# A change to a kernel

A Trainium2 kernel in Tile for eight cores. Each change is traced through the code before it is run; then its result is given, and at the end why.

## The inputs

From the reference program:

~~~python
D_MODEL = 1024
BATCH = 1
SEQ = 1024
DEPTH = 1
D_SSM = 1024
D_ATTN = 1024
D_MIX = D_SSM + D_ATTN
SSM_HEAD_DIM = 64
SSM_HEADS = D_SSM // SSM_HEAD_DIM
SSM_GROUPS = 2
SSM_HPG = SSM_HEADS // SSM_GROUPS
D_STATE = 128
D_CONV = 5
CHUNK = 128
CONV_CH = D_SSM + 2 * SSM_GROUPS * D_STATE
ATTN_HEAD_DIM = 64
ATTN_HEADS = D_ATTN // ATTN_HEAD_DIM
KV_HEADS = 4
Q_PER_KV = ATTN_HEADS // KV_HEADS
WINDOW = 128
BLK = 128
NUM_BUCKETS = 32
MAX_DISTANCE = 128
MAX_EXACT = 8
EPS = 1e-6
NEG_INF = -1e30
PROJ_SIZES = [
    D_SSM,
    CONV_CH,
    2 * SSM_HEADS,
    ATTN_HEADS * ATTN_HEAD_DIM,
    KV_HEADS * ATTN_HEAD_DIM,
    KV_HEADS * ATTN_HEAD_DIM,
    D_ATTN,
]
D_PROJ = int(sum(PROJ_SIZES))
PROJ_SPLITS = [int(s) for s in np.cumsum(PROJ_SIZES)[:-1]]
kernel_name = "hymba_ssd_swa_bidir_layer"
_drawn_inputs = setup_float32
def setup_float32(seed: int = 0) -> dict:
    key = jax.random.key(0)
    ks = jax.random.split(key, 16)
    f32 = jnp.float32
    x = jax.random.normal(ks[0], (BATCH, SEQ, D_MODEL), f32)
    norm_in_g = 1.0 + 0.02 * jax.random.normal(ks[1], (D_MODEL,), f32)
    w_in = jax.random.normal(ks[2], (D_MODEL, D_PROJ), f32) * D_MODEL ** -0.5
    conv_w = jax.random.normal(ks[3], (D_CONV, CONV_CH), f32) * D_CONV ** -0.5
    conv_b = 0.02 * jax.random.normal(ks[4], (CONV_CH,), f32)
    dt0 = jnp.exp(jax.random.uniform(ks[5], (2, SSM_HEADS), f32,
                                     math.log(1e-3), math.log(1e-1)))
    dt_bias = dt0 + jnp.log(-jnp.expm1(-dt0))
    a_log = jnp.log(jax.random.uniform(ks[6], (2, SSM_HEADS), f32, 1.0, 16.0))
    d_skip = 1.0 + 0.1 * jax.random.normal(ks[7], (SSM_HEADS,), f32)
    ssd_norm_g = 1.0 + 0.02 * jax.random.normal(ks[8], (D_SSM,), f32)
    rel_bias = 0.1 * jax.random.normal(ks[9], (NUM_BUCKETS, ATTN_HEADS), f32)
    sink = 0.5 * jax.random.normal(ks[10], (ATTN_HEADS,), f32)
    attn_norm_g = 1.0 + 0.02 * jax.random.normal(ks[11], (D_ATTN,), f32)
    w_out = jax.random.normal(ks[12], (DEPTH, D_MIX, D_MODEL), f32) * D_MIX ** -0.5
    final_norm_g = 1.0 + 0.02 * jax.random.normal(ks[13], (D_MODEL,), f32)
    return {"x": x, "norm_in_g": norm_in_g, "w_in": w_in, "conv_w": conv_w,
            "conv_b": conv_b, "dt_bias": dt_bias, "a_log": a_log, "d_skip": d_skip,
            "ssd_norm_g": ssd_norm_g, "rel_bias": rel_bias, "sink": sink,
            "attn_norm_g": attn_norm_g, "w_out": w_out, "final_norm_g": final_norm_g}
def setup_float32(seed=0):
    import zlib
    import numpy as np
    out = dict(_drawn_inputs(seed))
    spreads = {}
    factors = {'conv_b': 3.514,
     'ssd_norm_g': 6.181,
     'sink': 8.0,
     'attn_norm_g': 5.653,
     'final_norm_g': 2.738}
    for name, (base, spread) in spreads.items():
        noise = np.random.default_rng([zlib.crc32(name.encode()), seed]).standard_normal(out[name].shape)
        drawn = base * np.exp(spread * noise) if base else spread * noise
        out[name] = __import__('jax').numpy.asarray(drawn.astype(out[name].dtype))
    for name, factor in factors.items():
        out[name] = (out[name] * factor).astype(out[name].dtype)
    return out
def setup_inputs():
    return {k: jnp.asarray(v).astype(jnp.bfloat16) for k, v in setup_float32(0).items()}
~~~

## The kernel

This version passes the check below.

~~~python
import math
import numpy as np
import ml_dtypes
from concourse import mybir
import concourse.bass as bass
from concourse.replica_groups import get_cc_xor_peer_info
BF = mybir.dt.bfloat16
F32 = mybir.dt.float32
ACT = mybir.ActivationFunctionType
ALU = mybir.AluOpType
AX = mybir.AxisListType
ET = mybir.EngineType
GROUPS = [list(range(8))]
EPS = 1e-6
_dbg = None
def dump(name, ap):
    if _dbg is not None:
        _dbg(name, ap)
def input_shard_spec():
    return {"x": (None, ("core_a", "core_b", "hbm"), None)}
def _consts():
    t = np.arange(128)
    eye = np.eye(128)
    ule = (t[:, None] <= t[None, :]).astype(np.float32)
    uge = (t[:, None] >= t[None, :]).astype(np.float32)
    sgt = (t[:, None] > t[None, :]).astype(np.float32)
    slt = (t[:, None] < t[None, :]).astype(np.float32)
    ones = np.ones((128, 128), np.float32)
    j = np.arange(512)
    rel = j - 255
    half = 16
    n = np.abs(rel)
    nf = np.maximum(n, 1).astype(np.float32)
    large = 8 + (np.log(nf / np.float32(8)) / np.float32(math.log(16.0)) * np.float32(8)).astype(np.int32)
    large = np.minimum(large, half - 1)
    bucket = (rel > 0).astype(np.int32) * half + np.where(n < 8, n, large)
    oh = np.zeros((128, 512), np.float32)
    inw = n <= 128
    oh[bucket[inw], j[inw]] = 1.0
    oh[32, ~inw] = -1e30
    oh = np.concatenate([oh[:, 510::-1], oh[:, 511:]], axis=1)
    return np.concatenate([eye, ule, uge, sgt, slt, ones, oh], axis=1).astype(ml_dtypes.bfloat16)
def kernel(tc, ins, outs):
    nc = tc.nc
    out = outs[0]
    V, S, P, T = nc.vector, nc.scalar, nc.gpsimd, nc.tensor
    cst_d = nc.inline_tensor(_consts(), name="cst_tab")
    vd = nc.dram_tensor("vd_scratch", [16, 512], BF)
    x = ins["x"]
    w_in = ins["w_in"]
    w_out = ins["w_out"]
    def peer(logical, node, x):
        q = get_cc_xor_peer_info(logical, x, node_id_4=node)
        return dict(pid=q.peer_pid, routing_id=q.peer_routing_id, dma_engine_mask=q.peer_dma_mask)
    def ndma(logical, node, x):
        return bin(peer(logical, node, x)["dma_engine_mask"]).count("1")
    def ring_send(cc, recv, to_next, to_prev):
        for arm in tc.SwitchCoreId([ET.Pool], n=256):
            r = arm.logical % 8
            if r < 7:
                cc.remote_dma(to_next[0], to_next[1], remote_sem=recv, **peer(arm.logical, arm.node_id_4, r ^ (r + 1)))
            if r > 0:
                cc.remote_dma(to_prev[0], to_prev[1], remote_sem=recv, **peer(arm.logical, arm.node_id_4, r ^ (r - 1)))
    def ring_wait(cc, recv, acquire):
        for arm in tc.SwitchCoreId([ET.Pool], n=256):
            r = arm.logical % 8
            n = 0
            for o in (r - 1, r + 1):
                if 0 <= o < 8:
                    n += ndma(arm.logical ^ r ^ o, arm.node_id_4, r ^ o)
            cc.wait_inc(recv, n, acquire=acquire)
    with tc.sbuf_pool(name="sb", bufs=1) as sb, tc.psum_pool(name="ps", bufs=1) as ps, \
            tc.manual_schedule(engines={ET.PE, ET.DVE, ET.Activation, ET.Pool, ET.SP}):
        SHARE = {"gr0": "cwr", "gr1": "oht", "every": "dg", "Wo0": "Wbc", "Wo1": "Wxs0", "Wo2": "Wxs1", "Wo3": "Wq0", "Sf": "af", "Sb": "ab",
                 "snd2": "Wkv", "yd": "E", "oat": "xhn",
                 "mine": "xn1", "res": "Wz0", "fin": "Wz1", "car": "Wkv", "carb": "xhn2", "gfin": "xs", "gas": "xn1", "th0": "xpre", "th1": "Wq1"}
        def st(shape, dt, name):
            return sb.tile(shape, dt, name=name, tag=SHARE.get(name, name))
        def pa(name, shape=(128, 512), dt=F32):
            return ps.tile(list(shape), dt, name=name, tag="A", bufs=6)
        def pt(name, shape=(128, 1024), dt=BF):
            return ps.tile(list(shape), dt, name=name, tag="T", bufs=2)
        def evac(out_ap, in_ap, eng):
            if eng == "V":
                V.tensor_copy(out=out_ap, in_=in_ap)
            else:
                S.activation(out_ap, in_ap, ACT.Copy)
        def after(inst, dep, why):
            tc.add_manual_dep(inst.ins, dep.ins.name,
                              mybir.DependencyInfo(mybir.DependencyClass.Sync, mybir.DependencyReason.DATA), reason=why)
        chain = []
        def big(eng, **kw):
            d = eng.dma_start(**kw)
            if len(chain) >= 4:
                after(d, chain[-4], "load window")
            chain.append(d)
            return d
        def wload(name, c0, n):
            t = st([128, 8, n], BF, name)
            for hh in range(4):
                big(nc.sync, out=t[:, hh * 2:(hh + 1) * 2, :],
                    in_=w_in[hh * 256:(hh + 1) * 256, c0:c0 + n].rearrange("(k p) c -> p k c", p=128))
            return t
        cst = st([128, 768], BF, "cst")
        oht = st([33, 512], BF, "oht")
        rb = st([33, 16], BF, "rb")
        cwr = st([6, 1536], BF, "cwr")
        cbr = st([1, 1024], BF, "cbr")
        gin = st([8, 128], BF, "gin")
        gsm = st([16, 128], BF, "gsm")
        small = st([128, 96], BF, "small")
        cst32 = st([128, 4], F32, "cst32")
        P.memset(cst32[:, 0:1], EPS)
        P.memset(cst32[:, 1:2], 1.0)
        P.memset(cst32[:, 2:3], 4.0 * EPS)
        P.memset(cst32[:, 3:4], -0.5)
        NHALF = cst32[:, 3:4]
        P.memset(rb[:], 1.0)
        EPSC = cst32[:, 0:1]
        ONE32 = cst32[:, 1:2]
        xh = st([4, 1024], BF, "xh")
        V.memset(xh[:], 0.0)
        knb = st([128, 2, 512], BF, "knb")
        V.memset(knb[:], 0.0)
        X1 = st([128, 1024], BF, "x1")
        nc.sync.dma_start(out=X1[:], in_=x[0, :, :])
        nc.scalar.dma_start(out=gin[:], in_=ins["norm_in_g"][:].rearrange("(k p) -> k p", p=128))
        nc.sync.dma_start(out=cst[:], in_=cst_d[:, 0:768])
        nc.scalar.dma_start(out=cwr[0:5, :], in_=ins["conv_w"][:, :])
        nc.scalar.dma_start(out=cwr[5:6, :], in_=ins["conv_b"][:].unsqueeze(0))
        S.preload_act_table_set("natural_log_exp_and_others")
        I = cst[:, 0:128]
        ULE = cst[:, 128:256]
        UGE = cst[:, 256:384]
        SGT = cst[:, 384:512]
        SLT = cst[:, 512:640]
        ONES = cst[:, 640:768]
        Wbc = wload("Wbc", 2048, 544)
        nc.sync.dma_start(out=small[:, 32:64], in_=ins["a_log"][:, :].flatten().partition_broadcast(128))
        nc.sync.dma_start(out=small[:, 0:32], in_=ins["dt_bias"][:, :].flatten().partition_broadcast(128))
        Wkv = wload("Wkv", 3616, 512)
        nc.sync.dma_start(out=oht[:], in_=cst_d[0:33, 768:1280])
        nc.sync.dma_start(out=rb[0:32, :], in_=ins["rel_bias"][:, :])
        nc.sync.dma_start(out=cbr[:], in_=ins["conv_b"][0:1024].unsqueeze(0))
        Wxs = [wload("Wxs0", 1024, 512)]
        nc.sync.dma_start(out=small[:, 64:80], in_=ins["d_skip"][:].partition_broadcast(128))
        nc.sync.dma_start(out=small[:, 80:96], in_=ins["sink"][:].partition_broadcast(128))
        nc.sync.dma_start(out=gsm[0:8, :], in_=ins["ssd_norm_g"][:].rearrange("(k p) -> k p", p=128))
        nc.sync.dma_start(out=gsm[8:16, :], in_=ins["attn_norm_g"][:].rearrange("(k p) -> k p", p=128))
        Wxs.append(wload("Wxs1", 1536, 512))
        Wq = [wload("Wq0", 2592, 512)]
        biasT = st([128, 16, 384], BF, "biasT")
        kpad = st([128, 3, 4, 128], BF, "kpad")
        V.memset(kpad[:], 0.0)
        negA = st([128, 32], F32, "negA")
        def rstd_of(dst, ss, n):
            S.activation(dst, ss, ACT.Ln, scale=1.0 / n, bias=EPSC)
            S.activation(dst, dst, ACT.Exp, scale=-0.5)
        junk = st([128, 1024], BF, "junk")
        def normed(src, n, tag):
            ss = st([n, 1], F32, "ss" + tag)
            rs = st([n, 1], F32, "rs" + tag)
            S.activation(junk[0:n, :], src[:], ACT.Square, accum_out=ss[:])
            S.activation(rs[:], ss[:], ACT.Ln, scale=1.0 / 1024, bias=EPSC[0:n])
            S.activation(rs[:], rs[:], ACT.Exp, scale=-0.5)
            return rs
        ss1 = st([128, 2], F32, "ss1")
        rs1 = st([128, 1], F32, "rs1")
        S.activation(junk[:, 0:512], X1[:, 0:512], ACT.Square, accum_out=ss1[:, 0:1])
        V.tensor_tensor_reduce(out=junk[:, 512:1024], in0=X1[:, 512:1024], in1=X1[:, 512:1024], scale=1.0, scalar=0.0,
                               op0=ALU.mult, op1=ALU.add, accum_out=ss1[:, 1:2])
        V.tensor_scalar(out=ss1[:, 1:2], in0=ss1[:, 1:2], scalar1=1.0 / 1024, scalar2=EPS, op0=ALU.mult, op1=ALU.add)
        S.activation(rs1[:], ss1[:, 0:1], ACT.Ln, scale=1.0 / 1024, bias=ss1[:, 1:2])
        S.activation(rs1[:], rs1[:], ACT.Exp, scale=-0.5)
        xn1 = st([128, 1024], BF, "xn1")
        for i in range(2):
            V.tensor_scalar(out=xn1[:, i * 512:(i + 1) * 512], in0=X1[:, i * 512:(i + 1) * 512], scalar1=rs1[:], scalar2=None, op0=ALU.mult)
        warm = pa("warm")
        for i in range(2):
            T.matmul(warm[:], I, cst[:, 0:512], start=True, stop=True)
        gip = pa("gip", (128, 8))
        T.matmul(gip[:], gin[:], cst[0:8, 0:8], start=True, stop=True)
        gI = st([128, 8], F32, "gI")
        V.tensor_copy(out=gI[:], in_=gip[:])
        tp1 = pt("tpx1")
        for k in range(8):
            T.transpose(tp1[:, k * 128:(k + 1) * 128], xn1[:, k * 128:(k + 1) * 128], I)
        cps = pa("cps", (128, 72))
        for t in range(12):
            T.matmul(cps[:, t * 6:(t + 1) * 6], cwr[:, t * 128:(t + 1) * 128], cst[0:6, 0:6], start=True, stop=True)
        cw = st([128, 12, 6], F32, "cw")
        dg = st([128, 12, 5, 128], BF, "dg")
        def diag(t, eng):
            if eng == "P":
                P.tensor_tensor(out=dg[:, t, :, :], in0=I.unsqueeze(1).to_broadcast([128, 5, 128]),
                                in1=cw[:, t, 0:5].unsqueeze(2).to_broadcast([128, 5, 128]), op=ALU.mult)
                return
            for k in range(5):
                if eng == "V":
                    V.tensor_scalar(out=dg[:, t, k, :], in0=I, scalar1=cw[:, t, k:k + 1], scalar2=None, op0=ALU.mult)
                else:
                    S.activation(dg[:, t, k, :], I, ACT.Copy, scale=cw[:, t, k:k + 1])
        OWN = slice(2, 130)
        HAL = slice(0, 132)
        edge = st([128, 2], F32, "edge")
        for arm in tc.SwitchCoreId([ET.Pool], n=256):
            r = arm.logical % 8
            P.memset(edge[:, 0:1], 1e30 if r == 0 else 0.0)
            P.memset(edge[:, 1:2], 1e30 if r == 7 else 0.0)
        hT = st([128, 8, 132], BF, "hT")
        rcv = st([128, 8, 264], BF, "rcv")
        cm = tc.collective(replica_groups=GROUPS, shared_outs=[xh[:], knb[:], rcv[:]], sems=3)
        cc = cm.__enter__()
        xrecv, krecv, recv = cc.sems
        ring_send(cc, xrecv, (xh[0:2, :], X1[126:128, :]), (xh[2:4, :], X1[0:2, :]))
        ring_wait(cc, xrecv, [xh[:]])
        tpv = tp1[:].rearrange("p (k s) -> p k s", k=8)
        for k in (0, 4):
            V.tensor_tensor(out=hT[:, k:k + 4, 2:130], in0=tpv[:, k:k + 4, :], in1=gI[:, k:k + 4].unsqueeze(2).to_broadcast([128, 4, 128]), op=ALU.mult)
        V.tensor_copy(out=cw[:].rearrange("p a b -> p (a b)"), in_=cps[:])
        for t in (10, 11):
            diag(t, "P")
        xhn = st([4, 1024], BF, "xhn")
        rsh = normed(xh, 4, "h")
        V.tensor_scalar(out=xhn[:], in0=xh[:], scalar1=rsh[:], scalar2=None, op0=ALU.mult)
        S.activation(negA[:], small[:, 32:64], ACT.Exp)
        dps = pa("dps", (128, 32))
        for k in range(8):
            T.matmul(dps[:], hT[:, k, OWN], Wbc[:, k, 512:544], start=(k == 0), stop=(k == 7))
        tph = pt("tph", (128, 32))
        for k in range(8):
            T.transpose(tph[:, k * 4:(k + 1) * 4], xhn[:, k * 128:(k + 1) * 128], I[0:4, 0:4])
        tphv = tph[:].rearrange("p (k s) -> p k s", k=8)
        for c0, c1, d0 in ((0, 2, 0), (2, 4, 130)):
            V.tensor_tensor(out=hT[:, :, d0:d0 + 2], in0=tphv[:, :, c0:c1], in1=gI[:].unsqueeze(2).to_broadcast([128, 8, 2]), op=ALU.mult)
        u = st([128, 32], F32, "u")
        V.tensor_tensor(out=u[:], in0=dps[:], in1=small[:, 0:32], op=ALU.add)
        nu = st([128, 32], F32, "nu")
        V.scalar_tensor_tensor(out=nu[:], in0=u[:], scalar=-1.0, in1=u[:], op0=ALU.mult, op1=ALU.min)
        eu = st([128, 32], F32, "eu")
        S.activation(eu[:], nu[:], ACT.Exp)
        lu = st([128, 32], F32, "lu")
        S.activation(lu[:], eu[:], ACT.Ln, bias=ONE32)
        diag(8, "V")
        dt = st([128, 32], F32, "dt")
        V.scalar_tensor_tensor(out=dt[:], in0=u[:], scalar=0.0, in1=lu[:], op0=ALU.max, op1=ALU.add)
        a = st([128, 32], BF, "a")
        V.scalar_tensor_tensor(out=a[:], in0=dt[:], scalar=-1.0, in1=negA[:], op0=ALU.mult, op1=ALU.mult)
        xpre = st([128, 12, 132], BF, "xpre")
        def proj_pre(tiles, wt, c0, eng):
            pp = pa("pp_pre", (128, 3 * 132))
            n = len(tiles)
            for i, t in enumerate(tiles):
                for k in range(8):
                    T.matmul(pp[:, i * 132:(i + 1) * 132], wt[:, k, c0 + i * 128:c0 + (i + 1) * 128], hT[:, k, HAL],
                             start=(k == 0), stop=(k == 7))
            evac(xpre[:, tiles[0]:tiles[0] + n, :].rearrange("p a b -> p (a b)"), pp[:, 0:n * 132], eng)
        bc = st([128, 4, 128], BF, "bc")
        def conv_bc(i):
            pc = pa("pc", (128, 128))
            for k in range(5):
                T.matmul(pc[:], dg[:, 8 + i, k, :], xpre[:, 8 + i, k:k + 128], start=(k == 0), stop=(k == 4))
            S.activation(bc[:, i, :], pc[:], ACT.Silu, bias=cw[:, 8 + i, 5:6])
        xs = st([128, 1024], BF, "xs")
        def conv_xs(hf):
            pc = pa("pcx")
            T.matmul(pc[:], ONES[0:1, :], cbr[:, hf * 512:(hf + 1) * 512], start=True, stop=False)
            for t in range(4):
                for k in range(5):
                    T.matmul(pc[:, t * 128:(t + 1) * 128], xpre[:, hf * 4 + t, k:k + 128], dg[:, hf * 4 + t, k, :],
                             start=False, stop=(k == 4 and t == 3))
            S.activation(xs[:, hf * 512:(hf + 1) * 512], pc[:], ACT.Silu)
        proj_pre([8, 9], Wbc, 0, "V")
        diag(9, "V")
        proj_pre([10, 11], Wbc, 256, "V")
        cps2 = pa("cps2", (128, 96))
        T.matmul(cps2[:, 0:16], ULE, a[:, 0:16], start=True, stop=True)
        T.matmul(cps2[:, 16:32], UGE, a[:, 16:32], start=True, stop=True)
        T.matmul(cps2[:, 32:64], ONES, a[:], start=True, stop=True)
        T.matmul(cps2[:, 64:80], SGT, a[:, 0:16], start=True, stop=True)
        T.matmul(cps2[:, 80:96], SLT, a[:, 16:32], start=True, stop=True)
        kvs = st([128, 512], BF, "kvs")
        kp = pa("kp", (128, 256))
        for hf in range(2):
            for k in range(8):
                T.matmul(kp[:, hf * 128:(hf + 1) * 128], Wkv[:, k, hf * 128:(hf + 1) * 128], hT[:, k, OWN], start=(k == 0), stop=(k == 7))
        evac(kvs[:, 0:256], kp[:], "S")
        vp = pa("vp", (128, 256))
        for k in range(8):
            T.matmul(vp[:], hT[:, k, OWN], Wkv[:, k, 256:512], start=(k == 0), stop=(k == 7))
        evac(kvs[:, 256:512], vp[:], "S")
        diag(4, "V")
        for t in (0, 1, 2, 3):
            diag(t, "P")
        ring_send(cc, krecv, (knb[:, 0, :], kvs[:]), (knb[:, 1, :], kvs[:]))
        ecs = st([128, 96], F32, "ecs")
        S.activation(ecs[:], cps2[:], ACT.Exp)
        S.preload_act_table_set("silu_and_others")
        af = st([128, 16, 128], BF, "af")
        ab = st([128, 16, 128], BF, "ab")
        def bc128(o, c, m, q, eng):
            hs = slice(q * 8, (q + 1) * 8)
            eng.tensor_tensor(out=o[:, hs, :], in0=a[:, c + q * 8:c + (q + 1) * 8].unsqueeze(2).to_broadcast([128, 8, 128]),
                              in1=m.unsqueeze(1).to_broadcast([128, 8, 128]), op=ALU.mult)
        wd = st([128, 32], F32, "wd")
        bc128(ab, 16, UGE, 0, V)
        V.tensor_tensor(out=wd[:], in0=dt[:], in1=ecs[:, 64:96], op=ALU.mult)
        bc128(af, 0, ULE, 0, P)
        snd = st([128, 8, 264], BF, "snd")
        cdv = ecs[:, 32:64].rearrange("p (r d h) -> p d r h", r=2, d=8)
        shi = snd[:, :, 256:260].rearrange("p d (r h) -> p d r h", r=2)
        slo = snd[:, :, 260:264].rearrange("p d (r h) -> p d r h", r=2)
        P.tensor_copy(out=shi, in_=cdv)
        P.tensor_tensor(out=slo, in0=cdv, in1=shi, op=ALU.subtract)
        for t in (5, 6, 7):
            diag(t, "P")
        bc128(af, 0, ULE, 1, P)
        for i in range(4):
            conv_bc(i)
        vps = pa("vps", (16, 512))
        T.matmul(vps[:], rb[:], oht[:], start=True, stop=True)
        vsb = st([16, 512], BF, "vsb")
        V.tensor_scalar(out=vsb[:], in0=vps[:], scalar1=-1.0, scalar2=None, op0=ALU.mult)
        proj_pre([0, 1, 2], Wxs[0], 0, "V")
        proj_pre([3], Wxs[0], 384, "S")
        proj_pre([4, 5, 6], Wxs[1], 0, "V")
        proj_pre([7], Wxs[1], 384, "S")
        cbp = pa("cbp", (128, 256))
        for g in range(2):
            T.matmul(cbp[:, g * 128:(g + 1) * 128], bc[:, g, :], bc[:, 2 + g, :], start=True, stop=True)
        gps = pa("gps", (128, 16))
        T.matmul(gps[:], gsm[:], cst[0:16, 0:16], start=True, stop=True)
        gcol = st([128, 16], F32, "gcol")
        tpb = pt("tpb", (128, 256))
        for g in range(2):
            T.transpose(tpb[:, g * 128:(g + 1) * 128], bc[:, g, :], I)
        Bsn = st([128, 2, 128], BF, "Bsn")
        V.tensor_copy(out=Bsn[:].rearrange("p a b -> p (a b)"), in_=tpb[:])
        cbf = st([128, 2, 128], BF, "cbf")
        cbb = st([128, 2, 128], BF, "cbb")
        cbv = cbp[:].rearrange("p (g l) -> p g l", g=2)
        V.tensor_tensor(out=cbf[:], in0=cbv, in1=ULE.unsqueeze(1).to_broadcast([128, 2, 128]), op=ALU.mult)
        V.tensor_tensor(out=cbb[:], in0=cbv, in1=UGE.unsqueeze(1).to_broadcast([128, 2, 128]), op=ALU.mult)
        V.tensor_copy(out=gcol[:], in_=gps[:])
        conv_xs(0)
        conv_xs(1)
        nc.sync.dma_start(out=vd[:, :], in_=vsb[:])
        Wq.append(wload("Wq1", 3104, 512))
        for hh in range(4):
            big(nc.sync, out=biasT[:, hh * 4:(hh + 1) * 4, 0:384], in_=bass.AP(vd, hh * 4 * 512, [[1, 128], [512, 4], [1, 384]]))
        Wz = [wload(f"Wz{i}", 512 * i, 512) for i in range(2)]
        Wga = [wload(f"Wga{i}", 4128 + 512 * i, 512) for i in range(2)]
        xs3 = xs[:].rearrange("p (h d) -> p h d", h=16)
        Xf = st([128, 16, 64], BF, "Xf")
        Xb = st([128, 16, 64], BF, "Xb")
        xsD = st([128, 16, 64], BF, "xsD")
        Xfd = st([128, 16, 64], BF, "Xfd")
        Xbd = st([128, 16, 64], BF, "Xbd")
        def xmul(o, w, c, g, eng):
            hs = slice(g * 8, (g + 1) * 8)
            eng.tensor_tensor(out=o[:, hs, :], in0=xs3[:, hs, :],
                              in1=w[:, c + g * 8:c + (g + 1) * 8].unsqueeze(2).to_broadcast([128, 8, 64]), op=ALU.mult)
        def state(g):
            for di, Xd in ((0, Xfd), (1, Xbd)):
                sp = pa("sp")
                T.matmul(sp[:], Bsn[:, g, :], Xd[:, g * 8:(g + 1) * 8, :].rearrange("p a b -> p (a b)"), start=True, stop=True)
                evac(snd[:, g * 4:(g + 1) * 4, di * 128:(di + 1) * 128], sp[:].rearrange("p (d f) -> p d f", d=4), "VS"[di])
        xmul(Xfd, wd, 0, 0, V)
        xmul(Xbd, wd, 16, 0, V)
        state(0)
        zs = st([128, 1024], BF, "zs")
        gas = st([128, 1024], BF, "gas")
        xmul(Xfd, wd, 0, 1, V)
        xmul(Xbd, wd, 16, 1, V)
        bc128(ab, 16, UGE, 1, V)
        qT = st([128, 8, 128], BF, "qT")
        QP = {}
        def qproj(hf):
            QP[hf] = qp = pa("qp")
            for j in range(4):
                for k in range(8):
                    T.matmul(qp[:, j * 128:(j + 1) * 128], Wq[hf][:, k, j * 128:(j + 1) * 128], hT[:, k, OWN], start=(k == 0), stop=(k == 7))
        def q_evac(hf, engs):
            qv = QP[hf][:].rearrange("p (a m s) -> p a m s", a=2, m=2)
            for e in range(2):
                for aa in range(2):
                    o_ = qT[aa * 64:(aa + 1) * 64, hf * 4 + e * 2:hf * 4 + e * 2 + 2, :]
                    i_ = qv[e * 64:(e + 1) * 64, aa]
                    if engs[e * 2 + aa] == "S":
                        S.activation(o_, i_, ACT.Copy, scale=-0.125)
                    else:
                        V.tensor_scalar(out=o_, in0=i_, scalar1=-0.125, scalar2=None, op0=ALU.mult)
        qproj(0)
        ring_wait(cc, krecv, [knb[:]])
        for b, src in ((1, kvs[:, 0:256]), (0, knb[:, 0, 0:256]), (2, knb[:, 1, 0:256])):
            sv = src.rearrange("p (h s) -> p h s", h=2)
            P.tensor_copy(out=kpad[0:64, b, 0::2, :], in_=sv[0:64])
            P.tensor_copy(out=kpad[64:128, b, 1::2, :], in_=sv[64:128])
        xmul(Xf, dt, 0, 0, P)
        xmul(Xb, dt, 16, 0, P)
        xmul(xsD, small, 64, 0, P)
        state(1)
        q_evac(0, "SSSS")
        inc = cc.remote_dma_broadcast_einops(rcv[:], snd[:], remote_sem=recv, rearrange="R p S f -> S p R f")
        cc.wait_inc(recv, inc, acquire=[rcv[:]])
        cm.__exit__(None, None, None)
        rdec = st([128, 8, 4], F32, "rdec")
        P.tensor_tensor(out=rdec[:, :, 0:2], in0=rcv[:, :, 256:258], in1=rcv[:, :, 260:262], op=ALU.add)
        P.tensor_tensor(out=rdec[:, ::-1, 2:4], in0=rcv[:, :, 258:260], in1=rcv[:, :, 262:264], op=ALU.add)
        S.preload_act_table_set("exp_and_others")
        E = st([128, 16, 128], BF, "E")
        def e_block(q):
            gp = pa("gp")
            T.matmul(gp[:], SGT, af[:, q * 4:(q + 1) * 4, :].rearrange("p a b -> p (a b)"), start=True, stop=False)
            T.matmul(gp[:], SLT, ab[:, q * 4:(q + 1) * 4, :].rearrange("p a b -> p (a b)"), start=False, stop=True)
            S.activation(E[:, q * 4:(q + 1) * 4, :].rearrange("p a b -> p (a b)"), gp[:], ACT.Exp)
        Sf = st([128, 16, 128], BF, "Sf")
        Sb = st([128, 16, 128], BF, "Sb")
        def s_mul(g, eng):
            hs = slice(g * 8, (g + 1) * 8)
            eng.tensor_tensor(out=Sf[:, hs, :], in0=E[:, hs, :], in1=cbf[:, g, :].unsqueeze(1).to_broadcast([128, 8, 128]), op=ALU.mult)
            eng.tensor_tensor(out=Sb[:, hs, :], in0=E[:, hs, :], in1=cbb[:, g, :].unsqueeze(1).to_broadcast([128, 8, 128]), op=ALU.mult)
        snd2 = st([128, 8, 256], BF, "snd2")
        V.memset(snd2[:, 0, 0:128], 0.0)
        V.memset(snd2[:, 7, 128:256], 0.0)
        ctmp = st([128, 128], F32, "ctmp")
        def scan_f():
            for c in range(7):
                inc_ = rcv[:, c, 0:128]
                nxt = snd2[:, c + 1, 0:128]
                if c == 0:
                    P.tensor_copy(out=nxt, in_=inc_)
                    continue
                P.tensor_tensor(out=ctmp[:].rearrange("p (h d) -> p h d", h=2), in0=snd2[:, c, 0:128].rearrange("p (h d) -> p h d", h=2),
                                in1=rdec[:, c, 0:2].unsqueeze(2).to_broadcast([128, 2, 64]), op=ALU.mult)
                P.tensor_tensor(out=nxt, in0=ctmp[:], in1=inc_, op=ALU.add)
        def scan_b(lo, hi):
            for c in range(lo, hi):
                inc_ = rcv[:, 7 - c, 128:256]
                if c == 0:
                    V.tensor_copy(out=snd2[:, 6, 128:256], in_=inc_)
                    continue
                for h in range(2):
                    hs = slice(128 + h * 64, 192 + h * 64)
                    V.scalar_tensor_tensor(out=snd2[:, 6 - c, hs], in0=snd2[:, 7 - c, hs], scalar=rdec[:, c, 2 + h:3 + h],
                                           in1=rcv[:, 7 - c, hs], op0=ALU.mult, op1=ALU.add)
        vvb = [knb[:, 0, 256:512], kvs[:, 256:512], knb[:, 1, 256:512]]
        yps, yos = {}, {}
        ys = st([128, 1024], BF, "ys")
        sss = st([128, 2], F32, "sss")
        rs_ = st([128, 2], F32, "rs_")
        def y_diag(g):
            yps[g] = yp = pa("yp")
            T.matmul(yp[:], I, xsD[:, g * 8:(g + 1) * 8, :].rearrange("p a b -> p (a b)"), start=True, stop=False)
            for h in range(8):
                T.matmul(yp[:, h * 64:(h + 1) * 64], Sf[:, g * 8 + h, :], Xf[:, g * 8 + h, :], start=False, stop=False)
                T.matmul(yp[:, h * 64:(h + 1) * 64], Sb[:, g * 8 + h, :], Xb[:, g * 8 + h, :], start=False, stop=False)
        rcv2 = st([128, 8, 256], BF, "rcv2")
        r2v = rcv2[:].rearrange("p c (d f) -> p c d f", d=2)
        def a2a2():
            with tc.collective(replica_groups=GROUPS, shared_outs=[rcv2[:]], sems=1) as cc:
                (recv,) = cc.sems
                inc = cc.remote_dma_broadcast_einops(rcv2[:], snd2[:], remote_sem=recv, rearrange="R p S f -> S p R f")
                xmul(Xf, dt, 0, 1, P)
                xmul(Xb, dt, 16, 1, P)
                xmul(xsD, small, 64, 1, P)
                s_mul(1, P)
                cc.wait_inc(recv, inc, acquire=[rcv2[:]])
        scan_f()
        every32 = st([128, 4096], F32, "every")
        qproj(1)
        q_evac(1, "SSSS")
        Wo = []
        for i in range(4):
            t = st([128, 4, 1024], BF, f"Wo{i}")
            r0 = i * 512
            for hh in range(4):
                big(nc.sync, out=t[:, hh:hh + 1, :], in_=w_out[0, r0 + hh * 128:r0 + (hh + 1) * 128, :].rearrange("(k p) c -> p k c", p=128))
            Wo.append(t)
        gfin = st([128, 1024], BF, "gfin")
        nc.sync.dma_start(out=gfin[:], in_=ins["final_norm_g"][:].partition_broadcast(128))
        nsk = st([128, 16], F32, "nsk")
        V.tensor_scalar(out=nsk[:], in0=small[:, 80:96], scalar1=-1.0, scalar2=None, op0=ALU.mult)
        for hh in range(2):
            hs = slice(hh * 8, (hh + 1) * 8)
            V.tensor_scalar(out=biasT[:, hs, 0:128], in0=biasT[:, hs, 0:128], scalar1=edge[:, 1:2], scalar2=None, op0=ALU.add)
            V.tensor_scalar(out=biasT[:, hs, 256:384], in0=biasT[:, hs, 256:384], scalar1=edge[:, 0:1], scalar2=None, op0=ALU.add)
        nm = st([128, 16], F32, "nm")
        nskp = st([128, 16], F32, "nskp")
        V.tensor_copy(out=nskp[:].rearrange("p (f j a) -> p f j a", f=2, j=4), in_=nsk[:].rearrange("p (f a j) -> p f j a", f=2, a=2))
        den = st([128, 16], F32, "den")
        oat = st([128, 16, 64], BF, "oat")
        heads = [(hf, j, aa) for hf in range(2) for j in range(4) for aa in range(2)]
        SP, LG, PB, PT_, OP = {}, {}, {}, {}, {}
        def hid(i):
            hf, j, aa = heads[i]
            return hf * 8 + aa * 4 + j
        def a_scores(i):
            hf, j, aa = heads[i]
            h = hid(i)
            SP[i] = pa("sps", (128, 384))
            T.matmul(SP[i][:].rearrange("p (b s) -> p b s", b=3), qT[:, hf * 4 + (j % 2) * 2 + j // 2, :], kpad[:, :, hf * 2 + aa, :],
                     start=True, stop=True)
            LG[i] = sb.tile([128, 384], F32, name="lg", tag="lg", bufs=3)
            V.tensor_tensor_reduce(out=LG[i][:], in0=SP[i][:], in1=biasT[:, h, ::-1], scale=1.0, scalar=nsk[:, h:h + 1],
                                   op0=ALU.add, op1=ALU.min, accum_out=nm[:, i:i + 1])
        ES = {}
        def a_exp(i):
            h = hid(i)
            PB[i] = sb.tile([128, 384], BF, name="pb", tag="pb", bufs=4)
            S.activation(PB[i][:], LG[i][:], ACT.Exp, bias=nm[:, i:i + 1], scale=-1.0, accum_out=den[:, i:i + 1])
            if i % 4 == 3:
                es = ES[i // 4] = st([128, 4], F32, f"es{i // 4}")
                V.tensor_tensor(out=es[:], in0=nm[:, i - 3:i + 1], in1=nskp[:, i - 3:i + 1], op=ALU.subtract)
                S.activation(es[:], es[:], ACT.Exp)
        def cv4(ap, q):
            return ap[:, q // 2 * 512:(q // 2 + 1) * 512].rearrange("p (a j e d) -> p a j e d", a=2, j=2, e=2)[:, :, q % 2, :, :]
        GR = {}
        def es_fin(q):
            es = ES[q]
            V.tensor_tensor(out=es[:], in0=es[:], in1=den[:, q * 4:q * 4 + 4], op=ALU.add)
            V.reciprocal(out=es[:], in_=es[:])
        def a_gr(q, eng):
            GR[q] = st([128, 2, 2, 64], F32, f"gr{q}")
            for aa in range(2):
                eng.tensor_tensor(out=GR[q][:, aa, :, :], in0=cv4(gas[:], q)[:, aa], in1=ES[q][:, aa::2].unsqueeze(2).to_broadcast([128, 2, 64]), op=ALU.mult)
        def a_gate(q):
            V.tensor_tensor(out=ya[:, q * 256:(q + 1) * 256], in0=OP[q // 2][:, q % 2 * 256:(q % 2 + 1) * 256], in1=GR[q][:].rearrange("p a e d -> p (a e d)"), op=ALU.mult)
        def a_sq(q):
            S.activation(junk[:, q * 256:(q + 1) * 256], ya[:, q * 256:(q + 1) * 256], ACT.Square, accum_out=ssa[:, q:q + 1])
        def a_tr(i):
            tpp = pt("tpp", (128, 384))
            for b in range(3):
                T.transpose(tpp[:, b * 128:(b + 1) * 128], PB[i][:, b * 128:(b + 1) * 128], I)
            PT_[i] = sb.tile([128, 384], BF, name="pT", tag="pT", bufs=4)
            evac(PT_[i][:], tpp[:], "VS"[i % 2])
        def a_pv(i):
            hf, j, aa = heads[i]
            h = hid(i)
            if i % 8 == 0:
                OP[hf] = pa("op_")
            kv = hf * 2 + aa
            for b in range(3):
                c0 = j // 2 * 256 + aa * 128 + j % 2 * 64
                T.matmul(OP[hf][:, c0:c0 + 64], PT_[i][:, b * 128:(b + 1) * 128], vvb[b][:, kv * 64:(kv + 1) * 64],
                         start=(b == 0), stop=(b == 2))
        def y_off(g):
            for di in range(2):
                yos[g, di] = yo = pa("yo")
                T.matmul(yo[:].rearrange("p (c f) -> p c f", c=4), bc[:, 2 + g, :], r2v[:, g * 4:(g + 1) * 4, di, :], start=True, stop=True)
        YT = {}
        def y_scale(g):
            tmp = []
            for di in range(2):
                tt = st([128, 8, 64], BF, f"yt{g}{di}")
                V.tensor_tensor(out=tt[:], in0=yos[g, di][:].rearrange("p (h d) -> p h d", h=8),
                                in1=ecs[:, di * 16 + g * 8:di * 16 + g * 8 + 8].unsqueeze(2).to_broadcast([128, 8, 64]), op=ALU.mult)
                tmp.append(tt[:].rearrange("p a b -> p (a b)"))
            YT[g] = tmp
        def y_sum(g):
            y_diag(g)
            for di in range(2):
                T.matmul(yps[g][:], I, YT[g][di], start=False, stop=(di == 1))
        def y_mul(g):
            sl = slice(g * 512, (g + 1) * 512)
            V.tensor_tensor(out=ys[:, sl], in0=yps[g][:], in1=zs[:, sl], op=ALU.mult)
        ssa = st([128, 4], F32, "ssa")
        ya = oat[:].rearrange("p a b -> p (a b)")
        GP, TH = {}, {}
        def g_mm(i, ks):
            W = (Wz + Wga)[i]
            if ks == 0:
                GP[i] = pa("gap")
            for k in range(ks * 4, ks * 4 + 4):
                T.matmul(GP[i][:], hT[:, k, OWN], W[:, k, :], start=(k == 0), stop=(k == 7))
        def g_tanh(i):
            TH[i] = st([128, 512], F32, f"th{i % 2}")
            S.activation(TH[i][:], GP[i][:], ACT.Tanh, scale=0.5)
        def g_silu2(i):
            dst = (zs, gas)[i // 2]
            V.scalar_tensor_tensor(out=dst[:, i % 2 * 512:(i % 2 + 1) * 512], in0=TH[i][:], scalar=1.0, in1=GP[i][:], op0=ALU.add, op1=ALU.mult)
        def y_sq(g):
            S.activation(junk[:, g * 512:(g + 1) * 512], ys[:, g * 512:(g + 1) * 512], ACT.Square, accum_out=sss[:, g:g + 1])
        def y_rstd(g):
            S.activation(rs_[:, g:g + 1], sss[:, g:g + 1], ACT.Ln, scale=1.0 / 512, bias=cst32[:, 2:3])
            S.activation(rs_[:, g:g + 1], rs_[:, g:g + 1], ACT.Exp, scale=-0.5)
        yT = [st([128, 8, 128], BF, f"yT{i}") for i in range(2)]
        oacc, aacc = {}, []
        res = st([128, 1024], F32, "res")
        def korig(k):
            return k // 4 * 4 + k % 2 * 2 + k % 4 // 2
        def o_tr(which, y, ks, engs):
            tp = pt("tpy")
            for k in ks:
                T.transpose(tp[:, k * 128:(k + 1) * 128], y[:, k * 128:(k + 1) * 128], I)
            tv = tp[:].rearrange("p (k s) -> p k s", k=8)
            if engs == "X":
                g0, g1 = (which * 8 + korig(k) for k in ks)
                V.tensor_scalar(out=yT[which][:, ks[0], :], in0=tv[:, ks[0], :], scalar1=gcol[:, g0:g0 + 1], scalar2=None, op0=ALU.mult)
                S.activation(yT[which][:, ks[1], :], tv[:, ks[1], :], ACT.Copy, scale=gcol[:, g1:g1 + 1])
                return
            k = ks[0]
            gv = gcol[:, which * 8 + k:which * 8 + k + 4]
            if which:
                gv = gv.rearrange("p (a j) -> p j a", a=2)
                V.tensor_tensor(out=yT[1][:, k:k + 4, :].rearrange("p (j a) s -> p j a s", j=2), in0=tv[:, k:k + 4, :].rearrange("p (j a) s -> p j a s", j=2),
                                in1=gv.unsqueeze(3).to_broadcast([128, 2, 2, 128]), op=ALU.mult)
            else:
                V.tensor_tensor(out=yT[0][:, k:k + 4, :], in0=tv[:, k:k + 4, :], in1=gv.unsqueeze(2).to_broadcast([128, 4, 128]), op=ALU.mult)
        def o_mm(g, i):
            ob = oacc.setdefault((g, i), pa(f"oacc{g}{i}"))
            for k in range(g * 4, g * 4 + 4):
                T.matmul(ob[:], yT[0][:, k, :], Wo[g][:, k % 4, i * 512:(i + 1) * 512], start=(k % 4 == 0), stop=(k % 4 == 3))
        def o_res(g, i):
            sl = slice(i * 512, (i + 1) * 512)
            V.scalar_tensor_tensor(out=res[:, sl], in0=oacc[g, i][:], scalar=rs_[:, g:g + 1], in1=(X1, res)[g][:, sl], op0=ALU.mult, op1=ALU.add)
        def a_mm(i, ks):
            if not aacc:
                aacc.extend([pa("aacc0"), pa("aacc1")])
            for k in ks:
                T.matmul(aacc[i][:], yT[1][:, k, :], Wo[2 + k // 4][:, korig(k) % 4, i * 512:(i + 1) * 512], start=(k == 0), stop=(k == ks[-1] and k == 7))
        L1, L2, L3 = 1, 3, 5
        fill = {}
        def at(i, f, *a):
            fill.setdefault(i, []).append(lambda: f(*a))
        at(0, e_block, 0)
        at(0, e_block, 1)
        at(1, e_block, 2)
        at(1, e_block, 3)
        at(2, scan_b, 0, 4)
        at(3, scan_b, 4, 7)
        at(3, a2a2)
        at(4, s_mul, 0, V)
        at(7, es_fin, 0)
        at(10, es_fin, 1)
        at(14, es_fin, 2)
        at(17, es_fin, 3)
        for i, u in enumerate((2, 4, 6, 11)):
            at(u, g_mm, i, 0)
            at(u + 1, g_mm, i, 1)
            at(u + 2, g_tanh, i)
            at(u + 3, g_silu2, i)
        at(9, y_off, 0)
        at(10, y_scale, 0)
        at(11, y_off, 1)
        at(11, y_sum, 0)
        at(12, y_scale, 1)
        at(12, y_mul, 0)
        at(13, y_sum, 1)
        at(13, y_sq, 0)
        at(14, y_mul, 1)
        at(15, y_sq, 1)
        at(11, a_gr, 0, P)
        at(12, a_gr, 1, P)
        at(13, lambda: P.memset(every32[:], 0.0))
        at(15, a_gr, 2, P)
        at(14, a_gate, 0)
        at(14, a_gate, 1)
        at(15, a_sq, 0)
        at(15, a_sq, 1)
        at(14, o_tr, 0, ys, range(0, 4), (4,))
        at(15, o_mm, 0, 0)
        at(16, o_mm, 0, 1)
        at(16, y_rstd, 0)
        at(16, o_tr, 1, ya, range(0, 4), (4,))
        at(17, o_res, 0, 0)
        at(17, o_res, 0, 1)
        at(17, o_tr, 0, ys, range(4, 8), (4,))
        at(17, a_gr, 3, V)
        at(17, a_gate, 2)
        at(17, a_sq, 2)
        at(17, y_rstd, 1)
        at(18, o_mm, 1, 0)
        at(18, o_mm, 1, 1)
        at(19, o_tr, 1, ya, (4, 5), "X")
        at(19, a_mm, 0, range(4))
        at(19, o_res, 1, 0)
        at(19, o_res, 1, 1)
        for i in range(16 + L3):
            if i < 16:
                a_scores(i)
            if L1 <= i < 16 + L1:
                a_exp(i - L1)
            if L2 <= i < 16 + L2:
                a_tr(i - L2)
            if i >= L3:
                a_pv(i - L3)
            if i == 15:
                S.preload_act_table_set("natural_log_exp_and_others")
            for f in fill.get(i, ()):
                f()
        a_gate(3)
        o_tr(1, ya, (6, 7), "X")
        a_sq(3)
        a_mm(1, range(4))
        a_mm(0, (4, 5))
        a_mm(1, (4, 5))
        a_mm(0, (6, 7))
        a_mm(1, (6, 7))
        ra = st([128, 1], F32, "ra")
        V.tensor_reduce(out=ra[:], in_=ssa[:], axis=AX.X, op=ALU.add)
        S.activation(ra[:], ra[:], ACT.Ln, scale=1.0 / 1024, bias=cst32[:, 2:3])
        S.activation(ra[:], ra[:], ACT.Exp, scale=-0.5)
        fs = st([128, 2], F32, "fs")
        fr = st([128, 1], F32, "fr")
        fin = st([128, 1024], F32, "fin")
        mine = st([128, 1024], BF, "mine")
        HV = [slice(0, 512), slice(512, 1024)]
        for i in range(2):
            V.scalar_tensor_tensor(out=fin[:, HV[i]], in0=aacc[i][:], scalar=ra[:], in1=res[:, HV[i]], op0=ALU.mult, op1=ALU.add)
            S.activation(junk[:, HV[i]], fin[:, HV[i]], ACT.Square, accum_out=fs[:, i:i + 1])
        t32 = fin
        V.tensor_scalar(out=fr[:], in0=fs[:, 0:1], scalar1=1.0 / 1024, scalar2=EPS, op0=ALU.mult, op1=ALU.add)
        for i in range(2):
            V.tensor_tensor(out=t32[:, HV[i]], in0=fin[:, HV[i]], in1=gfin[:, HV[i]], op=ALU.mult)
        fr2 = st([128, 1], F32, "fr2")
        S.activation(fr2[:], fs[:, 1:2], ACT.Ln, scale=1.0 / 1024, bias=fr[:])
        S.activation(fr[:], fr2[:], ACT.Exp, scale=-0.5)
        V.tensor_scalar(out=mine[:, HV[0]], in0=t32[:, HV[0]], scalar1=fr[:], scalar2=None, op0=ALU.mult)
        S.activation(mine[:, HV[1]], t32[:, HV[1]], ACT.Copy, scale=fr[:])
        every = every32[:].bitcast(BF).rearrange("p (c r f) -> p c r f", c=4, r=8)
        outr = out[0].rearrange("(r p) (c f) -> p c r f", p=128, c=4)
        with tc.collective(replica_groups=GROUPS, shared_outs=[every], sems=4) as cc:
            sems = cc.sems
            for arm in tc.SwitchCoreId([ET.Pool], n=256):
                r = arm.logical % 8
                if r == 0:
                    cc.wait_entry_barrier(synchronizes=[every])
                    continue
                for c in range(4):
                    cc.remote_dma(every[:, c, r, :], mine[:, c * 256:(c + 1) * 256], remote_sem=sems[c], **peer(arm.logical, arm.node_id_4, r))
            nc.sync.dma_start(out=outr[:, :, 0, :], in_=mine[:].rearrange("p (c f) -> p c f", c=4))
            for c in range(4):
                for arm in tc.SwitchCoreId([ET.Pool], n=256):
                    if arm.logical % 8 == 0:
                        total = sum(ndma(arm.logical ^ k, arm.node_id_4, k) for k in range(1, 8))
                        cc.wait_inc(sems[c], total, acquire=[every[:, c]])
                nc.sync.dma_start(out=outr[:, c, 1:8, :], in_=every[:, c, 1:8, :])
~~~

## The check

Each version is built for the chip and then run in the instruction-level simulator with its race detector on. The run must end, and the outputs must be finite and agree with the reference within bounds. A version can fail by a data race, a semaphore race, a deadlock, NaN or inf, wrong values, a read of memory that it has not written, or a refusal by the build. The simulator fills memory that was never written with NaN and refuses most reads of bytes that still belong to an earlier tile. Tile gives a tile its slot at its first write; tiles of one tag take their slots in the order in which the code first writes them, while other ready work may be reordered; a deadlock over slots is found when the kernel is built. The race detector takes semaphore waits and drains, with what follows from them, as order. Queue order serves between TensorE's matmuls and transposes, except in the row-tile case below; on another engine it does not order a compute instruction's write after an earlier compute instruction's read, whatever the distance. It also counts as data races, when nothing orders them, two engines on one PSUM bank and 32-partition quadrant, reads included; two matmuls from different row tiles of one tiling mode into one bank and quadrant; and two Pool instructions in which different Q7 cores both read or both write the same 16 partitions, the cores being counted from each operand's start partition. A wait on an engine's compute instruction covers its earlier compute instructions. Most reads of SBUF or PSUM bytes last written under another tensor's name are refused, padding included.

## Change 1, to the kernel above

~~~diff
--- before.py
+++ after.py
@@ -525,7 +525,7 @@
             for aa in range(2):
                 eng.tensor_tensor(out=GR[q][:, aa, :, :], in0=cv4(gas[:], q)[:, aa], in1=ES[q][:, aa::2].unsqueeze(2).to_broadcast([128, 2, 64]), op=ALU.mult)
         def a_gate(q):
-            V.tensor_tensor(out=ya[:, q * 256:(q + 1) * 256], in0=OP[q // 2][:, q % 2 * 256:(q % 2 + 1) * 256], in1=GR[q][:].rearrange("p a e d -> p (a e d)"), op=ALU.mult)
+            V.tensor_tensor(out=ya[:, q * 256:(q + 1) * 256], in0=(OP[0][:, q * 256:(q + 1) * 256] if q < 2 else OP[q][:]), in1=GR[q][:].rearrange("p a e d -> p (a e d)"), op=ALU.mult)
         def a_sq(q):
             S.activation(junk[:, q * 256:(q + 1) * 256], ya[:, q * 256:(q + 1) * 256], ACT.Square, accum_out=ssa[:, q:q + 1])
         def a_tr(i):
@@ -537,12 +537,14 @@
         def a_pv(i):
             hf, j, aa = heads[i]
             h = hid(i)
-            if i % 8 == 0:
-                OP[hf] = pa("op_")
+            if i == 0:
+                OP[0] = pa("op_")
+            elif i in (8, 12):
+                OP[i // 4] = pa("op_", (128, 256))
             kv = hf * 2 + aa
             for b in range(3):
-                c0 = j // 2 * 256 + aa * 128 + j % 2 * 64
-                T.matmul(OP[hf][:, c0:c0 + 64], PT_[i][:, b * 128:(b + 1) * 128], vvb[b][:, kv * 64:(kv + 1) * 64],
+                c0 = (j // 2 * 256 if hf == 0 else 0) + aa * 128 + j % 2 * 64
+                T.matmul(OP[i // 4 if hf else 0][:, c0:c0 + 64], PT_[i][:, b * 128:(b + 1) * 128], vvb[b][:, kv * 64:(kv + 1) * 64],
                          start=(b == 0), stop=(b == 2))
         def y_off(g):
             for di in range(2):
@@ -635,47 +637,47 @@
         at(10, es_fin, 1)
         at(14, es_fin, 2)
         at(17, es_fin, 3)
-        for i, u in enumerate((2, 4, 6, 11)):
+        for i, u in enumerate((2, 4, 6, 10)):
             at(u, g_mm, i, 0)
             at(u + 1, g_mm, i, 1)
             at(u + 2, g_tanh, i)
             at(u + 3, g_silu2, i)
         at(9, y_off, 0)
-        at(10, y_scale, 0)
+        at(9, y_scale, 0)
+        at(10, y_sum, 0)
+        at(11, y_mul, 0)
         at(11, y_off, 1)
-        at(11, y_sum, 0)
         at(12, y_scale, 1)
-        at(12, y_mul, 0)
-        at(13, y_sum, 1)
+        at(12, y_sum, 1)
         at(13, y_sq, 0)
-        at(14, y_mul, 1)
+        at(13, y_mul, 1)
         at(15, y_sq, 1)
-        at(11, a_gr, 0, P)
-        at(12, a_gr, 1, P)
+        at(10, a_gr, 0, P)
+        at(10, a_gr, 1, P)
+        at(13, a_gate, 0)
+        at(13, a_gate, 1)
         at(13, lambda: P.memset(every32[:], 0.0))
         at(15, a_gr, 2, P)
-        at(14, a_gate, 0)
-        at(14, a_gate, 1)
         at(15, a_sq, 0)
         at(15, a_sq, 1)
         at(14, o_tr, 0, ys, range(0, 4), (4,))
+        at(15, o_tr, 1, ya, range(0, 4), (4,))
+        at(16, y_rstd, 0)
         at(15, o_mm, 0, 0)
         at(16, o_mm, 0, 1)
-        at(16, y_rstd, 0)
-        at(16, o_tr, 1, ya, range(0, 4), (4,))
-        at(17, o_res, 0, 0)
-        at(17, o_res, 0, 1)
-        at(17, o_tr, 0, ys, range(4, 8), (4,))
+        at(16, o_tr, 0, ys, range(4, 8), (4,))
         at(17, a_gr, 3, V)
         at(17, a_gate, 2)
         at(17, a_sq, 2)
+        at(17, o_res, 0, 0)
+        at(17, o_res, 0, 1)
         at(17, y_rstd, 1)
-        at(18, o_mm, 1, 0)
+        at(17, o_mm, 1, 0)
         at(18, o_mm, 1, 1)
-        at(19, o_tr, 1, ya, (4, 5), "X")
+        at(18, o_tr, 1, ya, (4, 5), "X")
+        at(18, o_res, 1, 0)
+        at(19, o_res, 1, 1)
         at(19, a_mm, 0, range(4))
-        at(19, o_res, 1, 0)
-        at(19, o_res, 1, 1)
         for i in range(16 + L3):
             if i < 16:
                 a_scores(i)
~~~

### Trace

1. The diff, in order.
 - `a_gate`: for q 2 and 3 it reads a whole tile `OP[q][:]`; for q 0 and 1 it still reads `OP[0]` halves.
 - `a_pv`: one full-bank `OP[0]` for heads 0-7, and new (128, 256) F32 tiles `OP[2]` (heads 8-11) and `OP[3]` (heads 12-15). All carry PSUM tag "A", six slots. `c0` is changed for hf 1.
 - Schedule: `g_mm` 3 starts at 10 instead of 11.
 - The schedule of `y_scale`, `y_sum`, `y_mul`, `a_gr`, `a_gate`, `o_tr`, `o_mm` and `o_res` mostly moves one or two trips earlier. No semaphore, SBUF tile or DMA is added.

2. Indices of the split accumulator. Heads are (hf, j, aa) with aa fastest.
 - Heads 8-11 have j = 0, 0, 1, 1, so `i // 4` = 2 and `c0` = `aa * 128 + j % 2 * 64` gives 0, 128, 64, 192.
 - Heads 12-15 have j = 2, 2, 3, 3, index 3, and the same four columns.
 - The old layout added 256 for j 2 and 3, and the old gate took `q % 2 * 256`. The new gate q=3 takes `OP[3][:]`, the same values. Shapes are [128, 256] against a `GR` view of 256.
 - All 256 columns of each new tile are written before the read, so no foreign or NaN bytes are read.
 - Creation: `elif i in (8, 12)` fires at the first head of each tile. No lookup precedes it.

3. Is each gate after its last matmul? `a_pv(i - 5)` runs at trip i.
 - Heads 0-7 end at trip 12, and gates 0 and 1 are at 13.
 - Heads 8-11 run at trips 13-16, and gate 2 is at 17.
 - Heads 12-15 run at 17-20, and `a_gate(3)` follows the loop.
 - At trip 13, `a_pv(8)` writes `OP[2]`, another live tile and so another bank than the `OP[0]` that DVE reads. Tile orders same-tile accesses itself.
 - Each head's `start=(b == 0)` clears the bits of the bank. Earlier heads there are closed groups whose data stay, as the Trainium skill's PSUM page states: only bits are cleared.

4. Does a lookup or value come too early among the moved calls? Fills run in registration order after scores, exp, tr and pv.
 - Trip 9: `g_silu2(2)`, `y_off(0)`, `y_scale(0)`. `yos[0, *]` exists and `rcv2` was waited for in `a2a2` at trip 3.
 - Trip 10: `es_fin(1)`, `g_mm(3, 0)`, `y_sum(0)`, `a_gr(0)`, `a_gr(1)`. `YT[0]` is from 9. `gas` columns 0:512 come from `g_silu2(2)` at 9. `ES[0]` was finished at 7, and `ES[1]` is finished earlier in this same trip. `es_fin(1)` needs head 7's exp, which ran at 8.
 - Trip 11: `g_mm(3, 1)`, `y_mul(0)`, `y_off(1)`. `zs` 0:512 is from trip 5.
 - Trip 12: `g_tanh(3)`, `y_scale(1)`, `y_sum(1)`. The scale is registered before the sum. `Sf`, `Xf` and `xsD` for g=1 are made in `a2a2`.
 - Trip 13: `g_silu2(3)`, `y_sq(0)`, `y_mul(1)`, gates 0 and 1, memset of `every32`. `zs` 512:1024 is from trip 7; `GR[0]` and `GR[1]` are from 10.
 - Trip 15: `a_gr(2)` reads `gas` 512:1024 (trip 13) and `ES[2]` (trip 14).
 - Trip 17: `es_fin(3)` after exp 15 at trip 16, then `a_gr(3)`, then `a_gate(2)` with `GR[2]`.

5. Output tail.
 - `o_tr(0, ys, 0..3)` at 14 uses `y_mul(0)` of 11. `o_tr(1, ya, 0..3)` at 15 uses the gates of 13.
 - `o_tr(0, ys, 4..7)` at 16 uses `y_mul(1)` of 13, and `o_mm(1, 0)` at 17 follows it.
 - `o_tr(1, ya, (4, 5))` at 18 uses gate 2 of 17.
 - `y_rstd(0)` at 16 follows `y_sq(0)` at 13 and precedes `o_res(0, *)` at 17. `y_rstd(1)` at 17 follows `y_sq(1)` at 15 and precedes `o_res(1, 0)` at 18.
 - `o_res(1, 1)` at 19 follows `o_mm(1, 1)` at 18. Both read `res` halves written at 17. No order is inverted.

6. Can tag "A" run out, making a slot cycle under the manual schedule? Live tiles with accesses still to come:
 - Trip 6: gap1, OP0, gap2, plus a scores tile while it is read: at most 4.
 - Trip 9: sps gone, gap2 released by silu, then OP0, yo, yo: 3.
 - Trip 10: OP0, gap3, yp0: 3. Trip 11: with sps 4; `y_mul(0)` frees yp0 before `y_off(1)` takes two: OP0, gap3, yo, yo = 4.
 - Trip 12: sps makes 5. `y_scale(1)` frees two, and yp1 is then the third.
 - Trip 13: OP0, gap3, yp1, sps = 4, then OP2, at most 5 even if sps is counted. Its fills free gap3, yp1 and OP0.
 - Trips 15-16: OP2, oacc00, oacc01, with sps not issued from 16 on. Trip 17: OP3 makes 4; gate 2 and both `o_res` free three before oacc10.
 - Trips 18-19: OP3, oacc10, oacc11, then OP3, oacc11, and `o_res(1, 1)` frees oacc11 before aacc0. At the end OP3, aacc0, aacc1.
 The peak is 5 of 6, so every first write has a slot whose last reader is earlier in program order.

7. Tag "T" has two slots. Every `tpp` and `tpy` is evacuated by instructions traced right after its transposes, so a new one finds its predecessor's reader already queued. No cycle arises.

8. SBUF tag sharing under the earlier calls.
 - `gr0` shares "cwr" and `gr1` shares "oht". Their readers (the `cps` and `vps` matmuls) lie before the loop, so writing at trip 10 instead of 11 or 12 still waits on finished users.
 - `th1` is rewritten at 12, while its former tile was last read at 7. `every32` still comes at 13 over `dg`, whose last readers are the convolutions.
 - `mine` over `gas` comes after `a_gr(3)` at 17. `res` over Wz0 comes after trip 3.

9. Pool order: `a_gr(0)` and `a_gr(1)` sit behind `cc.wait_inc(recv, inc, acquire=[rcv2[:]])` of trip 3. That wait depends only on sends and scans issued by trip 3 on every core. DVE's `y_scale(0)` at 9 also comes after `scan_b`, so nothing blocks a peer. The Pool operands of `a_gr` are all SBUF, starting at partition 0, so each core keeps its own 16 partitions.

10. Activation sets: the last Tanh moves to trip 12, before the `natural_log_exp_and_others` preload at 15. The first Ln in the loop is at 16. Nothing falls on a set without its function.

11. Weighing: indices, order, slots and sharing all close. The riskiest new access is the DVE read of `OP[2]` at 17 beside `a_pv(12)` writing `OP[3]`. The line `OP[i // 4] = pa("op_", (128, 256))` gives them separate banks, and the slot count stays at 5 or below. The forecast is a pass with unchanged values.

Verdict before the run: it passes the check (chance of passing: 93 in 100).

### Result

The version passed the check.

## Why change 1 passed

A near version deadlocked:

~~~text
concourse.bass_interp.DeadlockException: Deadlock detected!
Tile sps_2940 (needed by I-2941, InstMatmult from kernel.py::502) is waiting for a slot of tag 'A' of pool 'ps' (bufs=6); all of that tag's slots are held by gap_2911, op__2775, op__2860, yo_2916, yo_2918, yp_2920.
If the tiles on a line above must be live at the same time, raise bufs= for their tag or give some of them another tag.
Core 0, ins I-2943, InstCustomDveAnt from kernel.py::505 deadlocked waiting for instruction I-2941, InstMatmult from kernel.py::502 to complete in instruction I-2943
[cut]
~~~

From that version to this one:

~~~diff
--- before.py
+++ after.py
@@ -526,5 +526,5 @@
                 eng.tensor_tensor(out=GR[q][:, aa, :, :], in0=cv4(gas[:], q)[:, aa], in1=ES[q][:, aa::2].unsqueeze(2).to_broadcast([128, 2, 64]), op=ALU.mult)
         def a_gate(q):
-            V.tensor_tensor(out=ya[:, q * 256:(q + 1) * 256], in0=OP[q][:], in1=GR[q][:].rearrange("p a e d -> p (a e d)"), op=ALU.mult)
+            V.tensor_tensor(out=ya[:, q * 256:(q + 1) * 256], in0=(OP[0][:, q * 256:(q + 1) * 256] if q < 2 else OP[q][:]), in1=GR[q][:].rearrange("p a e d -> p (a e d)"), op=ALU.mult)
         def a_sq(q):
             S.activation(junk[:, q * 256:(q + 1) * 256], ya[:, q * 256:(q + 1) * 256], ACT.Square, accum_out=ssa[:, q:q + 1])
@@ -538,10 +538,12 @@
             hf, j, aa = heads[i]
             h = hid(i)
-            if i % 4 == 0:
+            if i == 0:
+                OP[0] = pa("op_")
+            elif i in (8, 12):
                 OP[i // 4] = pa("op_", (128, 256))
             kv = hf * 2 + aa
             for b in range(3):
-                c0 = aa * 128 + j % 2 * 64
-                T.matmul(OP[i // 4][:, c0:c0 + 64], PT_[i][:, b * 128:(b + 1) * 128], vvb[b][:, kv * 64:(kv + 1) * 64],
+                c0 = (j // 2 * 256 if hf == 0 else 0) + aa * 128 + j % 2 * 64
+                T.matmul(OP[i // 4 if hf else 0][:, c0:c0 + 64], PT_[i][:, b * 128:(b + 1) * 128], vvb[b][:, kv * 64:(kv + 1) * 64],
                          start=(b == 0), stop=(b == 2))
         def y_off(g):
@@ -636,5 +638,5 @@
         at(14, es_fin, 2)
         at(17, es_fin, 3)
-        for i, u in enumerate((2, 4, 6, 11)):
+        for i, u in enumerate((2, 4, 6, 10)):
             at(u, g_mm, i, 0)
             at(u + 1, g_mm, i, 1)
@@ -642,16 +644,16 @@
             at(u + 3, g_silu2, i)
         at(9, y_off, 0)
-        at(10, y_scale, 0)
+        at(9, y_scale, 0)
+        at(10, y_sum, 0)
+        at(11, y_mul, 0)
         at(11, y_off, 1)
-        at(11, y_sum, 0)
         at(12, y_scale, 1)
-        at(12, y_mul, 0)
-        at(13, y_sum, 1)
+        at(12, y_sum, 1)
         at(13, y_sq, 0)
-        at(14, y_mul, 1)
+        at(13, y_mul, 1)
         at(15, y_sq, 1)
         at(10, a_gr, 0, P)
         at(10, a_gr, 1, P)
-        at(12, a_gate, 0)
+        at(13, a_gate, 0)
         at(13, a_gate, 1)
         at(13, lambda: P.memset(every32[:], 0.0))
~~~

The place most likely to break is PSUM tag "A", `bufs=6`. The rule comes from the message: a new tile of the tag needs a free slot.

In the near version, `a_pv` opened a tile every four heads, so `OP[0]` and `OP[1]` were both live at the start of trip 12. Trip 11 had added `g_mm(3, 0)`'s gap, two yo from `y_off(1)` and the yp from `y_sum(0)`. These match the six printed holders: gap_2911, op__2775, op__2860, yo_2916, yo_2918 and yp_2920. The next scores tile, sps_2940, found no slot. The releasing reads (`y_scale(1)`, `y_mul(0)`, `a_gate(0)`) come after that trip's scores read on the same Vector queue. I-2943, likely that read, waits for matmul I-2941.

In this version `if i == 0: OP[0] = pa("op_")` keeps heads 0-7 in one bank. `at(10, y_sum, 0)` and `at(11, y_mul, 0)`, registered before `at(11, y_off, 1)`, end the yp before the two yo are opened. Trip 12 therefore starts with OP0, gap, yo and yo, and sps makes five. `OP[2]` first appears at trip 13. Starting `g_mm` 3 at 10 frees nothing by trip 12. Either of the two changes alone would leave room for that sps (not run). The kernel before the change held five there, and sps made six.

On a chip. No chip run of this version is shown, and a pass in the simulator leaves that open.

The trace in hindsight. The forecast was right. Step 6 decided it. A recount gives its figures: four live after trip 11, five with sps at 12, at most five at 13 when sps is counted, and three at the end.

Step 9 is false where it says `a_gr` sits "behind `cc.wait_inc(recv, inc, acquire=[rcv2[:]])`". That call executes nothing and holds no engine; later accesses to `rcv2`, here the `y_off` matmuls, wait for the count. The step's conclusion that nothing blocks still stands. Step 4 makes the same mistake where it says that "`rcv2` was waited for in `a2a2` at trip 3": the count is only announced there, and the wait falls on `y_off(0)` at trip 9. The data are still complete when they are read.

Step 11 ranks the `OP[2]` read at trip 17 as riskiest, but the near run shows that slot supply at trip 12 was the tighter place. The pass settles the slot, index and sharing doubts for the simulator.

To carry over. When an accumulator is split into more PSUM tiles, or its readers are rescheduled under a manual order, count the live tiles of the tag at each new tile's first write, not only at the start of a trip. When both reads are on the same queue, a slot counts as free only if its last reader is queued ahead of the read that needs the new tile.
